# Decoder layer: attention with pooling branch, memory attention, convolutional gated feed-forward

A Trainium2 kernel in raw Bass, and a series of changes to it. Each change is traced through the code, then its result is given.

Every projection runs through a stream of weight units: the scalar engine copies a raw weight unit into `whi`, the vector engine subtracts to get `wlo`, and the tensor engine issues three matmuls per block (high by high, high by low, low by high), in most projections into `acc[t]`. The scalar engine evacuates `acc[t]`, with a norm factor applied where one is given, and most transposes pass through the `tr` and `at` banks; those in `tr` are split again into high and low parts by the scalar and vector engines. The Pool engine builds the constants and the mask and multiplies gates and gains. Cumulative semaphore counts order all of it: each unit, fill, copy and evacuation has an index, and a consumer waits for a count worked out from that index, most often the index plus one.

## The inputs

The reference program's inputs, by name, type and shape:

~~~text
x: float32 [1, 256, 2048]
mem: float32 [1, 256, 2048]
positions: int32 [1, 256]
g_mix_pre: float32 [1, 2048]
w_in: float32 [1, 2048, 6208]
g_q_a: float32 [1, 512]
w_q_b: float32 [1, 512, 3072]
g_kv_a: float32 [1, 512]
w_kv_b: float32 [1, 512, 4096]
w_attn_br: float32 [1, 2048, 2048]
w_pool_grp: float32 [1, 4, 256, 256]
pool_scale: float32 [1, 1024]
w_pool_br: float32 [1, 1024, 2048]
w_mix_out: float32 [1, 2048, 2048]
g_mix_post: float32 [1, 2048]
g_mem_pre: float32 [1, 2048]
g_mem_kv: float32 [1, 2048]
w_mem_q: float32 [1, 2048, 2048]
w_mem_kv: float32 [1, 2048, 4096]
w_mem_o: float32 [1, 2048, 2048]
g_mem_post: float32 [1, 2048]
g_ffn_pre: float32 [1, 2048]
w_ffn_in: float32 [1, 2048, 11264]
conv_w: float32 [1, 3, 11264]
conv_b: float32 [1, 11264]
w_ffn_out: float32 [1, 5632, 2048]
g_ffn_post: float32 [1, 2048]
~~~

## The kernel

This version passes the check below. Parts that the changes do not touch are left out, as marked.

~~~python
from contextlib import ExitStack
import numpy as np
import concourse.bass as bass
from concourse import mybir
ALU = mybir.AluOpType
ACT = mybir.ActivationFunctionType
AX = mybir.AxisListType
F32 = mybir.dt.float32
F32R = mybir.dt.float32r
I32 = mybir.dt.int32
P = 128
NEG = -1.0e30
THETA = 10000.0
EPS = 1e-6
WINDOWS = (2, 4, 8, 16)
RAW_SLOTS = 4
AHEAD = 4
TWO_PI_A = 6.28125
TWO_PI_B = 0.0019350051879882812
TWO_PI_C = float(2 * np.pi - TWO_PI_A - TWO_PI_B)
ROUND = 12582912.0
def hybrid_layer(nc, a, out, x3_spill):
    S, D = a["x"].shape[1:]
    TT = S // P
    KD = D // P
    QL = a["w_q_b"].shape[1]
    KL = QL // P
    NH = 16
    NOPE, ROPE, VD = 128, 64, 128
    HALF = ROPE // 2
    PW = a["w_pool_br"].shape[1]
    KP = PW // P
    DFF = a["w_ffn_out"].shape[1]
    KF = DFF // P
    NC = 512
    ND = D // NC
    NF = DFF // NC
    QPAIR = 2 * (NOPE + ROPE)
    SCALE = float((NOPE + ROPE) ** -0.5)
    MHD = D // 4
    MSCALE = float(MHD ** -0.5)
    V_LAT = 0
    V_POOLIN = V_LAT + 2 * KD // 2
    V_KPE = V_POOLIN + 2 * KD // 2
    V_GRP = V_KPE + 4
    V_YP = V_GRP + 4
    V_ATT = V_YP + ND * KP // 2
    V_YA = V_ATT + NH // 2 * 12
    V_MIX = V_YA + ND * 8
    V_MKV = V_MIX + ND * 8
    V_MQ = V_MKV + 2 * ND * 8
    V_MO = V_MQ + ND * 8
    V_FIN = V_MO + ND * 8
    V_FOUT = V_FIN + 2 * NF * 8
    N_UNITS = V_FOUT + ND * 24
    U_LAT, U_POOLIN, U_KPE, U_YP, U_ATT = 0, 2, 4, 5, 9
    U_YA = U_ATT + 3 * NH // 2
    U_MIX = U_YA + ND
    U_MKV = U_MIX + ND
    U_MQ = U_MKV + 2 * ND
    U_MO = U_MQ + ND
    U_FIN = U_MO + ND
    U_FOUT = U_FIN + 2 * NF
    T_X, T_Q, T_C, T_D, T_Y, T_O = 0, 8, 10, 12, 16, 20
    T_MRG = T_O + NH // 2
    T_MEM = T_MRG + 8
    T_X2 = T_MEM + 8
    T_MOUT = T_X2 + 8
    T_X3 = T_MOUT + 8
    A_SET, A_KPE, A_PAIR = 0, 2, 3
    A_MK = A_PAIR + 5 * NH // 2
    A_MQ = A_MK + 2 * ND
    N_X, N_Q, N_C, N_MEM, N_Y1, N_X2, N_Y2, N_X3, N_Y3 = range(9)
    G_MIX, G_MEM, G_MEMKV, G_FFN = 0, KD, 2 * KD, 3 * KD
    G_Q, G_KV, G_POOL = 4 * KD, 4 * KD + KL, 4 * KD + 2 * KL
    NG = 4 * KD + 2 * KL + KP
    def rows(name):
        return a[name][0].rearrange("(k p) n -> p k n", p=P)
    w_in, w_qb, w_kvb = rows("w_in"), rows("w_q_b"), rows("w_kv_b")
    w_grp = a["w_pool_grp"][0].rearrange("g (c p) d -> p (g c) d", p=P)
    C_Q, C_C, C_PE, C_U = 0, QL, 2 * QL, 2 * QL + ROPE
    C_GA, C_GP = C_U + PW, C_U + PW + D
# ... lines 83 to 86 left out
    def sb(scope, name, shape, dt=F32):
        return scope.enter_context(nc.sbuf_tensor(name, shape, dt))
    def sem(name):
        return ctx.enter_context(nc.semaphore(name))
# ... lines 91 to 169 left out
    bank = [ctx.enter_context(nc.psum_tensor(f"bank{i}", [P, 512], F32)) for i in range(8)]
# ... lines 171 to 200 left out
    def filled(f):
        return f + 1 if isinstance(f, int) and f < T_Y else f + 1 - 4
    def f32(ap):
        return ap.bitcast(F32)
    SQ = {}
# ... lines 206 to 231 left out
        def column(c, w, col, n=NC, kd=KD):
            for j in range(kd // 4):
                load(c + j, j, w[:, 4 * j:4 * j + 4, bass.ds(col, n)], n)
# ... lines 235 to 274 left out
    def _(pool):
        pool.memset(ident[:, :], 0.0).then_inc(pm_step, 1)
        pool.wait_ge(pm_step, 1)
        pool.affine_select(out=ident[:, :], in_=ident[:, :], compare_op=ALU.not_equal, fill=1.0, base=0,
                           pattern=[[-1, P]], channel_multiplier=1).then_inc(ident_ok, 1)
        freq = np.float32(THETA) ** (-np.arange(0, ROPE, 2, dtype=np.float32) / np.float32(ROPE))
        for j in range(HALF):
            last = pool.memset(invf[:, j:j + 1], float(freq[j]))
        last.then_inc(consts_ok, 1)
        for g, w in enumerate(WINDOWS):
            pool.memset(pm1[:, g, :], 1.0 / w)
            last = pool.memset(pm0[:, g, w - 1:S], 1.0 / w)
            for t in range(w - 1):
                last = pool.memset(pm0[:, g, t:t + 1], 1.0 / (t + 1))
        last.then_inc(pm_step, 1)
        pool.wait_ge(pm_step, 2)
        n = 2
        for g, w in enumerate(WINDOWS):
            for pm, width in ((pm0, S), (pm1, P)):
                pool.affine_select(out=pm[:, g, :], in_=pm[:, g, :], compare_op=ALU.is_ge, fill=0.0, base=0,
                                   pattern=[[1, width]], channel_multiplier=-1).then_inc(pm_step, 1)
                n += 1
                pool.wait_ge(pm_step, n)
                pool.affine_select(out=pm[:, g, :], in_=pm[:, g, :], compare_op=ALU.is_ge, fill=0.0, base=w - 1,
                                   pattern=[[-1, width]], channel_multiplier=1).then_inc(pm_step, 1)
                n += 1
                pool.wait_ge(pm_step, n)
                pool.tensor_tensor(pm[:, g, 0:P], pm[:, g, 0:P], ident[:, :], ALU.subtract).then_inc(pm_ok, 1)
        pool.memset(mask[:, :], 0.0).then_inc(pm_step, 1)
        pool.wait_ge(pm_step, n + 1)
        for b in (0, 2):
            last = pool.affine_select(out=mask[:, b * P:(b + 1) * P], in_=mask[:, b * P:(b + 1) * P],
                                      compare_op=ALU.is_ge, fill=NEG, base=0, pattern=[[-1, P]],
                                      channel_multiplier=1)
            last.then_inc(consts_ok, 1)
        with pool.Fori(0, ND) as i:
            for t in range(TT):
                pool.wait_ge(acc_out[t], U_ATT + 6 * i + 6)
                ya = bufY[:, t, bass.ds(i * NC, NC)]
                pool.tensor_tensor(ya, ya, gp_sb[:, t, :], ALU.mult).then_inc(mp_ok, 1)
        def post(n, y, gain, k):
            pool.wait_ge(gpost_in, 16 * (k + 1))
            for j in range(ND):
                for t in range(TT):
                    pool.wait_ge(sq_done, SQ[n] + 2 * j + t + 1)
                    ya = y[:, t, j * NC:(j + 1) * NC]
                    pool.tensor_tensor(ya, ya, gain[:, j * NC:(j + 1) * NC], ALU.mult).then_inc(y_gained, 1)
        post(N_Y1, bufY, gpost, 0)
        with pool.Fori(0, ND) as i:
            pool.wait_ge(acc_out[0], U_MQ + 1 + i)
            pool.wait_ge(acc_out[1], U_MQ + 1 + i)
            pool.tensor_copy(mv_sb, memv[:, :, bass.ds(i * NC, NC)]).then_inc(mv_ok, 1)
        post(N_Y2, bufY, gpost, 1)
        post(N_Y3, y3, gpost3, 2)
    @block.tensor
    def _(pe):
        def unit(v, vs, lhs, kts, n, u, first, last):
            s = vs % AHEAD
            pe.wait_ge(lo_done, v + 1)
            for t in range(TT):
                if first and not (isinstance(u, int) and u == 0):
                    pe.wait_ge(acc_out[t], u)
                for kk, k in enumerate(kts):
                    hi, lo = lhs(0, k)[:, t * P:(t + 1) * P], lhs(1, k)[:, t * P:(t + 1) * P]
                    wh, wl = whi[:, s, kk * n:(kk + 1) * n], wlo[:, s, kk * n:(kk + 1) * n]
                    f, l = first and kk == 0, last and kk == len(kts) - 1
                    pe.matmul(acc[t][:, 0:n], hi, wh, start=f, stop=False)
                    pe.matmul(acc[t][:, 0:n], hi, wl, start=False, stop=False)
                    mm = pe.matmul(acc[t][:, 0:n], lo, wh, start=False, stop=l)
                if last and t == 0:
                    mm.then_inc(acc0_ready, 1)
            mm.then_inc(w_used, 1)
        def lhsA(part_, k):
            return actA[:, part_, k, :]
        def lhsB(part_, k):
            return actB[:, part_, k, :]
        def t_wait(f):
            if not (isinstance(f, int) and f < 2):
                pe.wait_ge(t_out, f - 1)
        def t_fill(f, fs, src, k):
            t_wait(f)
            for j in range(2):
                for t in range(TT):
                    o = j * S + t * P
                    mm = pe.transpose(tr[fs % 2][:, o:o + P], src[:, t, (k + j) * P:(k + j + 1) * P], ident[:, :])
            mm.then_inc(t_filled, 1)
        def at_wait(f):
            if not (isinstance(f, int) and f < 2):
                pe.wait_ge(at_out, f - 1)
        pe.wait_ge(ident_ok, 1)
        pe.wait_ge(g_in, 16 * 7)
        pe.transpose(at[0][:, 0:NG], grow[:, :], ident[0:NG, 0:NG]).then_inc(at_filled, 1)
        pe.wait_ge(x_in[0], 16)
        t_fill(T_X, 0, bufX, 0)
# ... lines 369 to 412 left out
        for g in range(4):
# ... lines 414 to 426 left out
            mm.then_inc(w_used, 1)
        pe.wait_ge(rope_ok, 1)
        for t in range(TT):
            mm = pe.transpose(at[A_KPE % 2][0:ROPE, t * P:(t + 1) * P], kpe[:, t, :], ident[:, :])
# ... lines 431 to 437 left out
        with pe.Fori(0, NH // 4) as i:
            for m in range(2):
                v, u, f = V_ATT + 24 * i + 12 * m, U_ATT + 6 * i + 3 * m, A_PAIR + 10 * i + 5 * m
                pair, fs = 2 * i + m, A_PAIR + 5 * m
                for k in range(12):
                    if k < 2:
                        unit(v + k, k, lambda h, kt: lat[:, h, kt, :], (2 * k, 2 * k + 1), QPAIR, u, k == 0, k == 1)
                    elif k < 4:
                        unit(v + k, k, lambda h, kt: lat[:, h, KL + kt, :], (2 * k - 4, 2 * k - 3), NC, u + 1,
                             k == 2, k == 3)
                    else:
                        unit(v + k, k, lhsA, (2 * k - 8, 2 * k - 7), NC, u + 2, k == 4, k == 11)
                    if k in (5, 6):
                        h = k - 5
                        for t in range(TT):
                            pe.wait_ge(acc_out[t], u + 2)
                        at_wait(f + h)
                        if k == 6:
                            pe.wait_ge(rope_ok, pair + 2)
                            at_wait(f + 2)
                        for t in range(TT):
                            pe.transpose(at[(fs + h) % 2][:, t * P:(t + 1) * P],
                                         q_sb[:, t, h * (NOPE + ROPE):h * (NOPE + ROPE) + NOPE], ident[:, :])
                            mm = pe.transpose(at[(fs + h) % 2][:, S + t * P:S + (t + 1) * P],
                                              kv_sb[:, t, 2 * h * P:(2 * h + 1) * P], ident[:, :])
                        mm.then_inc(at_filled, 1)
                    if k == 6:
                        for h in range(2):
                            o = h * (NOPE + ROPE) + NOPE
                            for t in range(TT):
                                mm = pe.transpose(at[fs % 2][0:ROPE, h * S + t * P:h * S + (t + 1) * P],
                                                  q_sb[:, t, o:o + ROPE], ident[:, :])
                        mm.then_inc(at_filled, 1)
                    if k in (7, 8):
# ... lines 472 to 479 left out
                    if k in (9, 10):
                        h = k - 9
                        pe.wait_ge(s_norm, 4 * pair + 2 * h + 2)
                        at_wait(f + 3 + h)
                        for b in range(3):
                            mm = pe.transpose(at[(fs + 3 + h) % 2][:, b * P:(b + 1) * P],
                                              prob[:, h, b * P:(b + 1) * P], ident[:, :])
                        mm.then_inc(at_filled, 1)
                    if k == 11:
                        pe.wait_ge(at_out, f + 5)
                        t_wait(T_O + pair)
                        for h in range(2):
                            vcol = slice((2 * h + 1) * P, (2 * h + 2) * P)
# ... lines 493 to 498 left out
        def column(v, u, lhs, job):
            for k in range(8):
                unit(v + k, k, lhs, (2 * k, 2 * k + 1), NC, u, k == 0, k == 7)
                job(k)
        def nothing(k):
            pass
        def merged(n):
            def job(k):
                if k in (1, 2):
                    pe.wait_ge(mrg_ok, 2 * n + 2)
                    t_fill(T_MRG + 2 * n + k - 1, k - 1, kch, 2 * (k - 1))
            return job
        def lhs_o(h, k):
            return actB[:, h, k, :]
        def ya_column(n, job):
            for k in range(8):
                if isinstance(n, int) and n == 0 and k == 6:
                    pe.wait_ge(t_out, T_O + 8)
                unit(V_YA + 8 * n + k, k, lhs_o, (2 * k, 2 * k + 1), NC, U_YA + n, k == 0, k == 7)
                job(k)
# ... lines 519 to 529 left out
        def mem_job(k):
            if k == 0:
                pe.wait_ge(mem_in, 16)
            t_fill(T_MEM + k, k, memv, 2 * k)
# ... lines 534 to 536 left out
        def mk_job(n):
            def job(k):
                if k == 1:
                    for t in range(TT):
                        pe.wait_ge(acc_out[t], U_MKV + n + 1)
                    for b in range(2):
                        at_wait(A_MK + 2 * n + b)
                        for j in range(2):
                            for t in range(TT):
# ... lines 546 to 553 left out
        def x2_job(k):
            pe.wait_ge(res_done, 8)
            t_fill(T_X2 + k, k, bufX, 2 * k)
            mk_job(ND - 1)(k)
# ... lines 558 to 560 left out
        def mem_head(n):
            def job(k):
                if k == 0:
                    for t in range(TT):
                        pe.wait_ge(acc_out[t], U_MQ + n + 1)
                    for b in range(2):
                        at_wait(A_MQ + 2 * n + b)
                        for j in range(2):
                            for t in range(TT):
                                mm = pe.transpose(at[(A_MQ + b) % 2][:, j * S + t * P:j * S + (t + 1) * P],
                                                  mq_sb[:, t, (2 * b + j) * P:(2 * b + j + 1) * P], ident[:, :])
                        mm.then_inc(at_filled, 1)
                if k == 2:
                    pe.wait_ge(at_out, A_MQ + 2 * n + 2)
                    for t in range(TT):
                        for d in range(4):
                            mm = pe.matmul(sc[0][:, t * S:(t + 1) * S], mqT[:, d, t * P:(t + 1) * P],
                                           memk[:, 4 * n + d, :], start=(d == 0), stop=(d == 3))
                    mm.then_inc(m_filled, 1)
                if k == 4:
                    pe.wait_ge(m_norm, 2 * n + 2)
                    for b in range(2):
                        for t in range(TT):
                            mm = pe.transpose(sc[1][:, b * S + t * P:b * S + (t + 1) * P],
                                              mp_sb[:, t, b * P:(b + 1) * P], ident[:, :])
                    mm.then_inc(mpT_filled, 1)
                if k in (5, 6):
                    pe.wait_ge(mpT_out, n + 1)
                    pe.wait_ge(mv_ok, n + 1)
                    t_wait(T_MOUT + 2 * n + k - 5)
                    for j in range(2):
                        d = 2 * (k - 5) + j
                        for b in range(2):
                            mm = pe.matmul(tr[(k - 5) % 2][:, j * S:(j + 1) * S], mv_sb[:, b, d * P:(d + 1) * P],
                                           mpT[:, b, :], start=(b == 0), stop=(b == 1))
                    mm.then_inc(t_filled, 1)
            return job
# ... lines 598 to 605 left out
                pe.wait_ge(t_out, T_MOUT + 8)
            unit(V_MO + k, k, lhs_o, (2 * k, 2 * k + 1), NC, U_MO, k == 0, k == 7)
            if k != 6:
                mem_head(ND - 1)(k)
        with pe.Fori(1, ND) as n:
            column(V_MO + 8 * n, U_MO + n, lhs_o, nothing)
        def a_fill(m, i, banks, done, freed):
            for t in range(TT):
                pe.wait_ge(acc_out[t], U_FIN + 2 * i + m + 1)
            pe.wait_ge(freed, 4 * i)
            for b in range(2):
                for j in range(2):
                    for t in range(TT):
                        mm = pe.transpose(banks[b][:, j * S + t * P:j * S + (t + 1) * P],
                                          a_sb[:, m, t, (2 * b + j) * P:(2 * b + j + 1) * P], ident[:, :])
                mm.then_inc(done, 1)
        def ffn_turn(i, first):
            for k in range(16):
# ... lines 624 to 626 left out
                            pe.wait_ge(res_done, 8 + k + 4)
                        t_fill(T_X3 + k + 2, k, bufX, 2 * (k + 2))
                    pe.wait_ge(t_out, T_X3 + k + 1)
                unit(V_FIN + 16 * i + k, k, lhsA, (2 * (k % 8), 2 * (k % 8) + 1), NC, U_FIN + 2 * i + k // 8,
                     k % 8 == 0, k % 8 == 7)
                if k == 1 and not first:
                    a_fill(1, i - 1, at, ua_filled, uconv)
                if k == 9:
                    a_fill(0, i, sc, ga_filled, gconv)
        pe.wait_ge(res_done, 8 + 2)
        t_fill(T_X3, 0, bufX, 0)
        t_fill(T_X3 + 1, 1, bufX, 2)
        ffn_turn(0, True)
        with pe.Fori(1, NF) as i:
            ffn_turn(i, False)
        def lhsG(h, k):
            return gT[:, h, k, :]
        def fout(n, first):
            k0 = 0
            for k in range(24):
                kc = (2, 2, 2, 2, 2, 1)[k % 6]
                if first and k0 <= 4 * (NF - 1) < k0 + kc:
                    pe.wait_ge(f_lo, 4 * NF)
                unit(V_FOUT + 24 * n + k, k, lhsG, range(k0, k0 + kc), NC, U_FOUT + n, k == 0, k == 23)
                k0 += kc
                if first and k == 1:
                    a_fill(1, NF - 1, at, ua_filled, uconv)
        pe.wait_ge(f_lo, 4 * NF - 4)
        fout(0, True)
        with pe.Fori(1, ND) as n:
            fout(n, False)
    @block.scalar
    def _(act):
# ... lines 660 to 668 left out
        def hi_at(base, i, per, k):
            ks = base + k + AHEAD
            c = (ks // 2) % RAW_SLOTS
            if isinstance(i, int):
                v = ks + per * i
                if v < N_UNITS:
                    hi(v, v)
                return
            act.wait_ge(w_loaded[c], 32 * (ks // 8 + 1) + i * (4 * per))
            act.wait_ge(w_used, base + k + 1 + i * per)
            act.activation(whi[:, ks % AHEAD, :], raw[:, c, ks % 2, :], ACT.Copy).then_inc(hi_done, 1)
        def evac(u, v, dst, n=None, width=NC, func=ACT.Copy):
            if n is not None:
                act.wait_ge(rstd_done, n + 1)
            for t in range(TT):
                if t == 0:
                    act.wait_ge(acc0_ready, u + 1)
                else:
                    act.wait_ge(w_used, v + 1)
                scale = 1.0 if n is None else rstd[:, n, t:t + 1]
                act.activation(dst[t], acc[t][:, 0:width], func, scale=scale).then_inc(acc_out[t], 1)
        def square(n, k, src, dst=None):
            j, t = k // 2, k % 2
            if SQ[n] + k > 0:
                act.wait_ge(sq_done, SQ[n] + k)
            act.activation(sc[0][:, :], src, ACT.Square,
                           accum_out=part[:, n, t, j:j + 1] if dst is None else dst).then_inc(sq_done, 1)
        def root(n):
            act.wait_ge(var_done, n + 1)
            act.activation(std[:, n, :], var[:, n, :], ACT.Sqrt).then_inc(std_done, 1)
        def t_split(f, fs, dst, scale=None, ready=None):
            if ready is None:
                act.wait_ge(t_filled, filled(f))
            else:
                act.wait_ge(w_used, ready)
            for j in range(2):
                act.activation(dst[j], tr[fs % 2][:, j * S:(j + 1) * S], ACT.Copy,
                               scale=1.0 if scale is None else gcol[:, scale + j:scale + j + 1]).then_inc(t_hi, 1)
        def at_copy(f, fs, dst, width=512, parts=P):
            act.wait_ge(at_filled, f + 1)
            act.activation(dst, at[fs % 2][0:parts, 0:width], ACT.Copy).then_inc(at_out, 1)
        act.dma_start(crow[:, 0:3, :], a["conv_w"][0].rearrange("c (f p) -> f c p", p=P)).then_inc(c_in, 16)
        act.dma_start(crow[:, 3, :], a["conv_b"][0].rearrange("(f p) -> f p", p=P)).then_inc(c_in, 16)
# ... lines 712 to 719 left out
        for k in range(16):
# ... lines 721 to 734 left out
            if k == 5:
                act.wait_ge(ang_ok, 1)
                act.activation(sinT[:, :, :], ang[:, :, :], ACT.Sin).then_inc(trig_ok, 1)
                act.activation(cosT[:, :, :], turns[:, :, :], ACT.Sin).then_inc(trig_ok, 1)
            if k % 8 == 7:
                for t in range(TT):
# ... lines 741 to 777 left out
        with act.Fori(0, NH // 4) as i:
            for m in range(2):
                v, u, f = V_ATT + 24 * i + 12 * m, U_ATT + 6 * i + 3 * m, A_PAIR + 10 * i + 5 * m
                pair, fs = 2 * i + m, A_PAIR + 5 * m
                for k in range(12):
                    if k == 1:
                        evac(u, v + 1, [q_sb[:, t, :] for t in range(TT)], N_Q, QPAIR)
                    if k == 3:
                        evac(u + 1, v + 3, [kv_sb[:, t, :] for t in range(TT)], N_C)
                    if k == 11 and m == 0:
                        evac(u + 2, v + 11, [bufX[:, t, bass.ds(i * NC, NC)] for t in range(TT)], N_X,
                             func=ACT.Sigmoid)
                    if k == 11 and m == 1:
                        act.wait_ge(mp_ok, 2 * i)
                        evac(u + 2, v + 11, [gp_sb[:, t, :] for t in range(TT)], N_X, func=ACT.Sigmoid)
                    hi_at(V_ATT, i, 24, 12 * m + k)
                    if k == 5:
                        at_copy(f, fs, qkT[:, 0, :])
                    if k == 6:
                        at_copy(f + 1, fs + 1, qkT[:, 1, :])
                        at_copy(f + 2, fs, qpeT[:, :, :].rearrange("p h s -> p (h s)"), 512, ROPE)
                    if k in (8, 9):
                        h = k - 8
                        act.wait_ge(s_nmax, 2 * pair + h + 1)
                        for t in range(TT):
                            pr = prob[:, h, t * P:(2 * t + 1) * P]
# ... lines 804 to 809 left out
        def merged(n):
            def job(k):
                if k in (1, 2):
                    t_split(T_MRG + 2 * n + k - 1, k - 1, [actA[:, 0, 4 * n + 2 * (k - 1) + j, :] for j in range(2)])
            return job
        def nothing(k):
            pass
        def column(base, u, n, i_dst, norm, job, split=False, y=None, before=nothing):
            for k in range(8):
                before(k)
                if k == 7:
                    evac(u + n, base + 8 * n + 7, i_dst, norm)
                hi_at(base, n, 8, k)
                job(k)
                if k == 7 and y is not None:
                    for t in range(TT):
                        act.wait_ge(acc_out[t], u + n + 1)
                        act.wait_ge(sq_done, SQ[y] + 2 * n + t)
                        act.activation(sc[0][:, :], i_dst[t], ACT.Square,
                                       accum_out=part[:, y, t, bass.ds(n, 1)]).then_inc(sq_done, 1)
        def chunk(buf, n):
            return [buf[:, t, bass.ds(n * NC, NC)] for t in range(TT)]
        kch_t = [kch[:, t, :] for t in range(TT)]
        act.wait_ge(mp_ok, 2 * ND)
        column(V_YA, U_YA, 0, kch_t, None, nothing)
        act.wait_ge(t_out, T_O + 8)
        act.dma_start(memv[:, :, :], memtok).then_inc(mem_in, 16)
        with act.Fori(1, ND) as n:
            column(V_YA, U_YA, n, kch_t, None, merged(n - 1))
        def mem_squares(k):
# ... lines 840 to 847 left out
        def mem_split(k):
            if k == 0:
                root(N_MEM)
            t_split(T_MEM + k, k, [actB[:, 0, 2 * k + j, :] for j in range(2)], G_MEMKV + 2 * k)
            if k == 7:
                act.dma_start(gpost, a["g_mix_post"].broadcast_to([P, D])).then_inc(gpost_in, 16)
# ... lines 854 to 863 left out
            def job(k):
                if k == 1:
                    for b in range(2):
                        at_copy(A_MK + 2 * n + b, A_MK + b,
                                memk[:, bass.ds(4 * n + 2 * b, 2), :].rearrange("p k s -> p (k s)"))
# ... lines 869 to 872 left out
        def x2_split(k):
            if k == 0:
                root(N_X2)
            t_split(T_X2 + k, k, [actA[:, 0, 2 * k + j, :] for j in range(2)], G_MEM + 2 * k)
            mk_job(ND - 1)(k)
# ... lines 878 to 880 left out
        def mem_head(n):
            def job(k):
                if k == 0:
                    for b in range(2):
                        at_copy(A_MQ + 2 * n + b, A_MQ + b, mqT[:, 2 * b:2 * b + 2, :].rearrange("p k s -> p (k s)"))
                if k == 3:
                    act.wait_ge(m_nmax, n + 1)
                    for t in range(TT):
                        act.activation(mp_sb[:, t, :], sc[0][:, t * S:(t + 1) * S], ACT.Exp, bias=mnmax[:, t:t + 1],
                                       scale=MSCALE, accum_out=msum[:, t:t + 1]).then_inc(m_exp, 1)
                if k == 4:
                    act.wait_ge(mpT_filled, n + 1)
                    act.activation(mpT, sc[1][:, :].rearrange("p (b s) -> p b s", b=2), ACT.Copy).then_inc(mpT_out, 1)
                if k in (5, 6):
                    t_split(T_MOUT + 2 * n + k - 5, k - 5,
                            [actB[:, 0, 4 * n + 2 * (k - 5) + j, :] for j in range(2)])
            return job
# ... lines 898 to 912 left out
        def up_job(i, k):
            q = k - 1
            act.wait_ge(f_mul, 4 * i + q + 1)
            act.activation(gT[:, 0, 4 * i + q, :], cu[:, q % 2, :], ACT.Copy).then_inc(f_hi, 1)
        def ffn_turn(i, first):
            for k in range(16):
# ... lines 919 to 934 left out
                if k == 12:
                    act.wait_ge(gconv, 4 * i + 4)
                    g = cg[:, :, :].rearrange("p f s -> p (f s)")
                    act.activation(g, g, ACT.Gelu_apprx_tanh).then_inc(gelu_ok, 1)
        root(N_Y2)
        ffn_turn(0, True)
# ... lines 941 to 943 left out
        def fout(n, first):
            for k in range(24):
                if k == 23:
                    evac(U_FOUT + n, V_FOUT + 24 * n + 23, chunk(y3, n))
                if not (isinstance(n, int) and n == ND - 1 and k >= 20):
                    hi_at(V_FOUT, n, 24, k)
                if first and k == 0:
                    act.wait_ge(w_used, V_FOUT)
                    act.dma_start(x3[:, :, :], x3_spill.rearrange("(t p) d -> p t d", p=P)).then_inc(x3_in, 16)
                if first and 1 <= k < 5:
                    up_job(NF - 1, k)
                if first and k == 6:
                    act.wait_ge(ua_filled, 2 * NF)
                    act.dma_start(gpost3, a["g_ffn_post"].broadcast_to([P, D])).then_inc(gpost_in, 16)
                if k == 23:
                    for t in range(TT):
                        act.wait_ge(acc_out[t], U_FOUT + n + 1)
                        act.wait_ge(sq_done, SQ[N_Y3] + 2 * n + t)
                        act.activation(sc[0][:, :], chunk(y3, n)[t], ACT.Square,
                                       accum_out=part[:, N_Y3, t, bass.ds(n, 1)]).then_inc(sq_done, 1)
        fout(0, True)
        with act.Fori(1, ND - 1) as n:
            fout(n, False)
        fout(ND - 1, False)
        root(N_Y3)
    @block.vector
    def _(dve):
        def lo(v, vs):
            c = (vs // 2) % RAW_SLOTS
            dve.wait_ge(hi_done, v + 1)
            dve.tensor_tensor(wlo[:, vs % AHEAD, :], raw[:, c, vs % 2, :], f32(whi[:, vs % AHEAD, :]),
                              ALU.subtract).then_inc(lo_done, 1)
        def lo_at(base, i, per, k):
            v = base + k + AHEAD + i * per
            if isinstance(v, int) and v >= N_UNITS:
                return
            lo(v, base + k + AHEAD if not isinstance(v, int) else v)
        def t_split(f, fs, hi_, lo_, scale=None):
            dve.wait_ge(t_hi, 2 * f + 2)
            for j in range(2):
                src = tr[fs % 2][:, j * S:(j + 1) * S]
                if scale is None:
                    op = dve.tensor_tensor(lo_[j], src, f32(hi_[j]), ALU.subtract)
                else:
                    op = dve.scalar_tensor_tensor(out=lo_[j], in0=src, scalar=gcol[:, scale + j:scale + j + 1],
                                                  in1=f32(hi_[j]), op0=ALU.mult, op1=ALU.subtract)
            op.then_inc(t_out, 1)
        def tiles(buf, k):
            return [[buf[:, h, k + j, :] for j in range(2)] for h in range(2)]
        def norm(n, parts, width=D):
            dve.wait_ge(sq_done, SQ[n] + parts)
            dve.tensor_reduce(ssq[:, n, :], part[:, n, :, :], AX.X, ALU.add).then_inc(sum_done, 1)
            dve.wait_ge(sum_done, n + 1)
            dve.tensor_scalar(var[:, n, :], ssq[:, n, :], 1.0 / width, EPS, ALU.mult, ALU.add).then_inc(var_done, 1)
            dve.wait_ge(std_done, n + 1)
            dve.reciprocal(rstd[:, n, :], std[:, n, :]).then_inc(rstd_done, 1)
        steps = [0]
        def step(op):
            op.then_inc(rope_step, 1)
            steps[0] += 1
            dve.wait_ge(rope_step, steps[0])
        def rotate(xs, first_step, rotations):
            dve.wait_ge(rope_ok, rotations)
            for h, x in enumerate(xs):
                x1, x2 = x[:, :, 0:HALF], x[:, :, HALF:ROPE]
                dve.tensor_tensor(rope_part(h, 0), x1, cosT[:, :, :], ALU.mult)
                dve.tensor_tensor(rope_part(h, 1), x2, sinT[:, :, :], ALU.mult)
                dve.tensor_tensor(rope_part(h, 2), x2, cosT[:, :, :], ALU.mult)
                last = dve.tensor_tensor(rope_part(h, 3), x1, sinT[:, :, :], ALU.mult)
            last.then_inc(rope_step, 1)
            dve.wait_ge(rope_step, first_step + 1)
            for h, x in enumerate(xs):
                dve.tensor_tensor(x[:, :, 0:HALF], rope_part(h, 0), rope_part(h, 1), ALU.subtract)
                last = dve.tensor_tensor(x[:, :, HALF:ROPE], rope_part(h, 2), rope_part(h, 3), ALU.add)
            last.then_inc(rope_ok, 1)
        def rope_part(h, j):
            return ropet[:, j, h * TT * HALF:(h + 1) * TT * HALF].rearrange("p (t c) -> p t c", t=TT)
        dve.memset(part[:, :, :, :], 0.0).then_inc(part_zero, 1)
        dve.wait_ge(at_out, 1)
        for k in range(4):
            t_split(T_X + k, k, *tiles(actA, 2 * k), G_MIX + 2 * k)
            lo(k, k)
        for k in range(16):
# ... lines 1027 to 1029 left out
            if k == 3:
                dve.wait_ge(pos_in, 16)
                dve.wait_ge(consts_ok, 1)
                step(dve.tensor_copy(posf[:, :], pos_i[:, :]))
                for t in range(TT):
# ... lines 1035 to 1041 left out
                step(dve.scalar_tensor_tensor(out=turns[:, :, :], in0=ang[:, :, :], scalar=-1.0, in1=ang[:, :, :],
                                              op0=ALU.mult, op1=ALU.min))
                dve.tensor_scalar(turns[:, :, :], turns[:, :, :], float(np.pi / 2), None, ALU.add).then_inc(ang_ok, 1)
            if k == 4:
                norm(N_X, 8)
# ... lines 1047 to 1056 left out
        for k in range(8):
            lo_at(V_KPE, 0, 8, k)
            if k in (0, 2):
                for f in (k, k + 1):
                    t_split(T_D + f, f, *tiles(actB, 2 * f))
            if k == 3:
                dve.wait_ge(trig_ok, 2)
                for t in range(TT):
                    dve.wait_ge(acc_out[t], U_KPE + 1)
                rotate([kpe[:, :, :]], steps[0], 0)
                steps[0] += 1
            if k >= 4:
                t_split(T_Y + k - 4, k - 4, *tiles(actB, KP + 2 * (k - 4)), G_POOL + 2 * (k - 4))
        with dve.Fori(0, ND // 2) as i:
            for k in range(8):
                lo_at(V_YP, i, 8, k)
        dve.wait_ge(consts_ok, 3)
        with dve.Fori(0, NH // 4) as i:
            for m in range(2):
                u, pair = U_ATT + 6 * i + 3 * m, 2 * i + m
                def row_max(h):
                    n = 2 * pair + h
                    dve.wait_ge(s_filled, n + 1)
                    dve.tensor_tensor(prob[:, h, 0:P], sc[h][:, 0:P], mask[:, 0:P], ALU.add).then_inc(s_max, 1)
                    dve.tensor_tensor_reduce(prob[:, h, P:3 * P], sc[h][:, P:3 * P], mask[:, P:3 * P], 1.0, -3.0e38,
                                             ALU.add, ALU.max, smax[:, h, 1:2]).then_inc(s_max, 1)
                    dve.wait_ge(s_max, 3 * n + 1)
                    dve.tensor_reduce(smax[:, h, 0:1], prob[:, h, 0:P], AX.X, ALU.max).then_inc(s_max, 1)
                    dve.wait_ge(s_max, 3 * n + 3)
                    dve.tensor_scalar(nmax[:, h, :], smax[:, h, :], -SCALE, None, ALU.mult).then_inc(s_nmax, 1)
                def normalise(h):
                    n = 2 * pair + h
                    dve.wait_ge(s_exp, 2 * n + 2)
                    dve.reciprocal(rsum[:, h, :], ssum[:, h, :]).then_inc(s_rsum, 1)
                    dve.wait_ge(s_rsum, n + 1)
                    for t in range(TT):
                        o = slice(t * P, (2 * t + 1) * P)
                        dve.tensor_scalar(prob[:, h, o], prob[:, h, o], rsum[:, h, t:t + 1], None,
                                          ALU.mult).then_inc(s_norm, 1)
                for k in range(12):
                    lo_at(V_ATT, i, 24, 12 * m + k)
                    if k == 3:
                        for t in range(TT):
                            dve.wait_ge(acc_out[t], u + 1)
                        rotate([q_sb[:, :, o:o + ROPE] for o in (NOPE, 2 * NOPE + ROPE)], steps[0] + pair, pair + 1)
                    if k == 7:
                        row_max(0)
                    if k == 8:
                        row_max(1)
                        normalise(0)
                    if k == 9:
# ... lines 1108 to 1110 left out
        def column(base, n, job):
            for k in range(8):
                lo_at(base, n, 8, k)
                job(k)
        def nothing(k):
            pass
        def merge(n):
            def job(k):
                if k == 0:
                    for t in range(TT):
                        dve.wait_ge(acc_out[t], U_YA + n + 1)
                        dve.wait_ge(mp_ok, 2 * ND)
                        y, g, b = (kch[:, t, :], bufX[:, t, bass.ds(n * NC, NC)], bufY[:, t, bass.ds(n * NC, NC)])
                        dve.tensor_tensor(y, y, g, ALU.mult).then_inc(mrg_mul, 1)
                        dve.wait_ge(mrg_mul, 2 * n + t + 1)
                        dve.tensor_tensor(y, y, b, ALU.add).then_inc(mrg_ok, 1)
                if k in (1, 2):
                    t_split(T_MRG + 2 * n + k - 1, k - 1, *tiles(actA, 4 * n + 2 * (k - 1)))
# ... lines 1129 to 1133 left out
        def mem_split(k):
            if k == 0:
                norm(N_MEM, 8)
            t_split(T_MEM + k, k, *tiles(actB, 2 * k), G_MEMKV + 2 * k)
# ... lines 1138 to 1140 left out
        def residual(n, r, q, y, x, dst, gained):
            t, o = q % 2, slice(q // 2 * NC, (q // 2 + 1) * NC)
            dve.wait_ge(y_gained, gained + q + 1)
            dve.scalar_tensor_tensor(out=dst[:, t, o], in0=y[:, t, o], scalar=rstd[:, n, t:t + 1], in1=x[:, t, o],
                                     op0=ALU.mult, op1=ALU.add).then_inc(res_done, 1)
        def x2_job(k):
            if k == 0:
# ... lines 1148 to 1154 left out
        def x2_split(k):
            if k == 0:
                norm(N_X2, 8)
            t_split(T_X2 + k, k, *tiles(actA, 2 * k), G_MEM + 2 * k)
# ... lines 1159 to 1161 left out
        def mem_head(n):
            def job(k):
                if k == 2:
                    dve.wait_ge(m_filled, n + 1)
                    dve.tensor_reduce(mmax[:, :], sc[0][:, :].rearrange("p (t s) -> p t s", t=TT), AX.X,
                                      ALU.max).then_inc(m_max, 1)
                    dve.wait_ge(m_max, n + 1)
                    dve.tensor_scalar(mnmax[:, :], mmax[:, :], -MSCALE, None, ALU.mult).then_inc(m_nmax, 1)
                if k == 3:
                    dve.wait_ge(m_exp, 2 * n + 2)
                    dve.reciprocal(mrsum[:, :], msum[:, :]).then_inc(m_rsum, 1)
                    dve.wait_ge(m_rsum, n + 1)
                    for t in range(TT):
                        dve.tensor_scalar(mp_sb[:, t, :], mp_sb[:, t, :], mrsum[:, t:t + 1], None,
                                          ALU.mult).then_inc(m_norm, 1)
                if k in (5, 6):
                    t_split(T_MOUT + 2 * n + k - 5, k - 5, *tiles(actB, 4 * n + 2 * (k - 5)))
            return job
# ... lines 1180 to 1189 left out
        with dve.Fori(1, ND) as n:
            column(V_MO, n, nothing)
        def conv(src, dst, col, first_step, done):
            dve.tensor_scalar(dst, src, ccol[:, 2, bass.ds(col, 1)], ccol[:, 3, bass.ds(col, 1)], ALU.mult,
                              ALU.add).then_inc(conv_step, 1)
            dve.wait_ge(conv_step, first_step + 1)
            dve.scalar_tensor_tensor(out=dst[:, 1:S], in0=src[:, 0:S - 1], scalar=ccol[:, 1, bass.ds(col, 1)],
                                     in1=dst[:, 1:S], op0=ALU.mult, op1=ALU.add).then_inc(conv_step, 1)
            dve.wait_ge(conv_step, first_step + 2)
            dve.scalar_tensor_tensor(out=dst[:, 2:S], in0=src[:, 0:S - 2], scalar=ccol[:, 0, bass.ds(col, 1)],
                                     in1=dst[:, 2:S], op0=ALU.mult, op1=ALU.add).then_inc(done, 1)
        def up_lo(i, q):
            dve.wait_ge(f_hi, 4 * i + q + 1)
            dve.tensor_tensor(gT[:, 1, 4 * i + q, :], cu[:, q % 2, :], f32(gT[:, 0, 4 * i + q, :]),
                              ALU.subtract).then_inc(f_lo, 1)
        def up_job(i, k):
            q = k - 1
            if 0 <= q < 4:
                dve.wait_ge(ua_filled, 2 * i + q // 2 + 1)
                dve.wait_ge(f_lo, 4 * i + max(q - 1, 0))
                conv(at[q // 2][:, q % 2 * S:(q % 2 + 1) * S], cu[:, q % 2, :], 4 * i + KF + q, 16 * i + 8 + 2 * q,
                     uconv)
                dve.wait_ge(gelu_ok, i + 1)
                dve.wait_ge(uconv, 4 * i + q + 1)
                dve.tensor_tensor(cu[:, q % 2, :], cu[:, q % 2, :], cg[:, q, :], ALU.mult).then_inc(f_mul, 1)
            if 1 <= q < 5:
                up_lo(i, q - 1)
        def ffn_turn(i, first):
            for k in range(16):
# ... lines 1219 to 1228 left out
                if 9 <= k < 13:
                    q = k - 9
                    dve.wait_ge(ga_filled, 2 * i + q // 2 + 1)
                    conv(sc[q // 2][:, q % 2 * S:(q % 2 + 1) * S], cg[:, q, :], 4 * i + q, 16 * i + 2 * q, gconv)
        norm(N_Y2, 8)
# ... lines 1234 to 1239 left out
        def fout(n, first):
            for k in range(24):
                if not (isinstance(n, int) and n == ND - 1 and k >= 20):
                    lo_at(V_FOUT, n, 24, k)
                if first and 1 <= k < 6:
                    up_job(NF - 1, k)
# ... lines 1246 to 1249 left out
        norm(N_Y3, 8)
        dve.wait_ge(rstd_done, N_Y3 + 1)
        dve.wait_ge(x3_in, 16)
        for q in range(8):
            residual(N_Y3, 0, q, y3, x3, y3, 16)
    ctx.close()
_INS = ["x", "mem", "positions", "g_mix_pre", "w_in", "g_q_a", "w_q_b", "g_kv_a", "w_kv_b", "w_attn_br",
        "w_pool_grp", "pool_scale", "w_pool_br", "w_mix_out", "g_mix_post", "g_mem_pre", "g_mem_kv", "w_mem_q",
        "w_mem_kv", "w_mem_o", "g_mem_post", "g_ffn_pre", "w_ffn_in", "conv_w", "conv_b", "w_ffn_out", "g_ffn_post"]
def kernel(**inputs):
# ... lines 1260 to 1263 left out
    for name in _INS:
        v = np.ascontiguousarray(inputs[name])
        arrays[f"in_{name}"] = v
        aps[name] = nc.dram_tensor(f"in_{name}", v.shape, mybir.dt.from_np(v.dtype), kind="ExternalInput").ap()
    shape = inputs["x"].shape
    out = nc.dram_tensor("out_x", shape, F32, kind="ExternalOutput").ap()
    spill = nc.dram_tensor("x3_spill", shape[1:], F32, kind="Internal").ap()
# ... lines 1271 to 1274 left out
~~~

## The check

Each version is built for the chip and then run in the instruction-level simulator with its race detector on. The run must end, and the outputs must be finite and agree with the reference within bounds. A version can fail by a data race (a PSUM bank conflict among them), a semaphore race, a deadlock, NaN or inf, wrong values, a read of memory that it has not written, or a refusal by the build. The simulator fills memory that was never written with NaN and refuses most reads of bytes that still belong to an earlier tile.

## Change 1, to the kernel above

~~~diff
--- before.py
+++ after.py
@@ -300,8 +300,8 @@
                 n += 1
                 pool.wait_ge(pm_step, n)
                 pool.tensor_tensor(pm[:, g, 0:P], pm[:, g, 0:P], ident[:, :], ALU.subtract).then_inc(pm_ok, 1)
-        pool.memset(mask[:, :], 0.0).then_inc(pm_step, 1)
-        pool.wait_ge(pm_step, n + 1)
+        pool.memset(mask[:, :], 0.0).then_inc(mp_ok, 1)
+        pool.wait_ge(mp_ok, 1)
         for b in (0, 2):
             last = pool.affine_select(out=mask[:, b * P:(b + 1) * P], in_=mask[:, b * P:(b + 1) * P],
                                       compare_op=ALU.is_ge, fill=NEG, base=0, pattern=[[-1, P]],
@@ -609,10 +609,11 @@
                 mem_head(ND - 1)(k)
         with pe.Fori(1, ND) as n:
             column(V_MO + 8 * n, U_MO + n, lhs_o, nothing)
-        def a_fill(m, i, banks, done, freed):
+        def a_fill(m, i, banks, done):
             for t in range(TT):
                 pe.wait_ge(acc_out[t], U_FIN + 2 * i + m + 1)
-            pe.wait_ge(freed, 4 * i)
+            if m == 1 or not isinstance(i, int) or i > 0:
+                pe.wait_ge(gconv, 4 * i + 4 * m)
             for b in range(2):
                 for j in range(2):
                     for t in range(TT):
@@ -630,9 +631,9 @@
                 unit(V_FIN + 16 * i + k, k, lhsA, (2 * (k % 8), 2 * (k % 8) + 1), NC, U_FIN + 2 * i + k // 8,
                      k % 8 == 0, k % 8 == 7)
                 if k == 1 and not first:
-                    a_fill(1, i - 1, at, ua_filled, uconv)
+                    a_fill(1, i - 1, at, ua_filled)
                 if k == 9:
-                    a_fill(0, i, sc, ga_filled, gconv)
+                    a_fill(0, i, sc, ga_filled)
         pe.wait_ge(res_done, 8 + 2)
         t_fill(T_X3, 0, bufX, 0)
         t_fill(T_X3 + 1, 1, bufX, 2)
@@ -650,7 +651,7 @@
                 unit(V_FOUT + 24 * n + k, k, lhsG, range(k0, k0 + kc), NC, U_FOUT + n, k == 0, k == 23)
                 k0 += kc
                 if first and k == 1:
-                    a_fill(1, NF - 1, at, ua_filled, uconv)
+                    a_fill(1, NF - 1, at, ua_filled)
         pe.wait_ge(f_lo, 4 * NF - 4)
         fout(0, True)
         with pe.Fori(1, ND) as n:
@@ -788,7 +789,7 @@
                         evac(u + 2, v + 11, [bufX[:, t, bass.ds(i * NC, NC)] for t in range(TT)], N_X,
                              func=ACT.Sigmoid)
                     if k == 11 and m == 1:
-                        act.wait_ge(mp_ok, 2 * i)
+                        act.wait_ge(mp_ok, 2 * i + 1)
                         evac(u + 2, v + 11, [gp_sb[:, t, :] for t in range(TT)], N_X, func=ACT.Sigmoid)
                     hi_at(V_ATT, i, 24, 12 * m + k)
                     if k == 5:
@@ -1003,7 +1004,8 @@
             steps[0] += 1
             dve.wait_ge(rope_step, steps[0])
         def rotate(xs, first_step, rotations):
-            dve.wait_ge(rope_ok, rotations)
+            if not isinstance(rotations, int):
+                dve.wait_ge(rope_ok, rotations)
             for h, x in enumerate(xs):
                 x1, x2 = x[:, :, 0:HALF], x[:, :, HALF:ROPE]
                 dve.tensor_tensor(rope_part(h, 0), x1, cosT[:, :, :], ALU.mult)
@@ -1070,7 +1072,7 @@
         with dve.Fori(0, ND // 2) as i:
             for k in range(8):
                 lo_at(V_YP, i, 8, k)
-        dve.wait_ge(consts_ok, 3)
+        dve.wait_ge(consts_ok, 2)
         with dve.Fori(0, NH // 4) as i:
             for m in range(2):
                 u, pair = U_ATT + 6 * i + 3 * m, 2 * i + m
@@ -1119,7 +1121,7 @@
                 if k == 0:
                     for t in range(TT):
                         dve.wait_ge(acc_out[t], U_YA + n + 1)
-                        dve.wait_ge(mp_ok, 2 * ND)
+                        dve.wait_ge(mp_ok, 2 * ND + 1)
                         y, g, b = (kch[:, t, :], bufX[:, t, bass.ds(n * NC, NC)], bufY[:, t, bass.ds(n * NC, NC)])
                         dve.tensor_tensor(y, y, g, ALU.mult).then_inc(mrg_mul, 1)
                         dve.wait_ge(mrg_mul, 2 * n + t + 1)
@@ -1206,10 +1208,12 @@
             q = k - 1
             if 0 <= q < 4:
                 dve.wait_ge(ua_filled, 2 * i + q // 2 + 1)
-                dve.wait_ge(f_lo, 4 * i + max(q - 1, 0))
+                if q < 2:
+                    dve.wait_ge(gelu_ok, i + 1)
+                else:
+                    dve.wait_ge(f_lo, 4 * i + q - 1)
                 conv(at[q // 2][:, q % 2 * S:(q % 2 + 1) * S], cu[:, q % 2, :], 4 * i + KF + q, 16 * i + 8 + 2 * q,
                      uconv)
-                dve.wait_ge(gelu_ok, i + 1)
                 dve.wait_ge(uconv, 4 * i + q + 1)
                 dve.tensor_tensor(cu[:, q % 2, :], cu[:, q % 2, :], cg[:, q, :], ALU.mult).then_inc(f_mul, 1)
             if 1 <= q < 5:
~~~

The change moves the mask memset's increment to mp_ok, raises two mp_ok waits, lowers the consts_ok wait to 2, and re-bases waits in a_fill, rotate and up_job. Two things are to be checked: whether consts_ok at 2 implies that every mask block row_max reads is written, and whether each mp_ok wait, in attention, before V_YA and in merge, still covers the multiplies it stood for.

`consts_ok` is raised three times on the Pool queue: once by the last `invf` memset and once in each trip of `for b in (0, 2)`, since `last.then_inc(consts_ok, 1)` stands inside that loop. Count 2 is reached when the `affine_select` on `mask[:, 0:128]` completes; the one on `mask[:, 256:384]` brings 3. After `dve.wait_ge(consts_ok, 2)`, `row_max(0)` of the first pair reads `mask[:, P:3 * P]`, columns 128 to 383. Its other wait, `s_filled`, concerns the scores in `sc[h]`. Nothing orders the read of columns 256 to 383 behind the second `affine_select`.

`mp_ok` now gets one increment from the memset, then two per Pool turn. `2 * i + 1` in attention and `2 * ND + 1` in `merge` count it in. The wait before `V_YA` stays at `2 * ND`, one multiply short; whether that matters to the evacuation behind it turns on where `kch` lies, which the printed lines do not show, while `merge`, which reads the product in `bufY`, has its own wait. None of these waits stands between the second `affine_select` and the first pair's `row_max(0)`, so the read of `mask` is a data race.

Verdict: it fails with a data race.

Result: the version failed with a data race.

~~~text
RaceCondition: Single-core race (core 0)
READ(mask) without proper synchronization with prior op WRITE(mask) which is Pool instruction #100, but this READ is only synchronized with Pool instructions through #99.
Prior Instruction I-1006 :  PL TensorScalarAffineSelect out=[dt.float32@mask_set+256:[[384, 128], [1, 128]]] in=[R[Pool_val_-246811958_1007], dt.float32@mask_set+256:[[384, 128], [1, 128]]] base=0 pattern=[[-1, 128]] channel_multiplier=1 compare_op=AluOpType.is_ge fill_value=nan  update:S[consts_ok]++1
[cut]
~~~

## Change 2, to the kernel above

~~~diff
--- before.py
+++ after.py
@@ -452,9 +452,6 @@
                         for t in range(TT):
                             pe.wait_ge(acc_out[t], u + 2)
                         at_wait(f + h)
-                        if k == 6:
-                            pe.wait_ge(rope_ok, pair + 2)
-                            at_wait(f + 2)
                         for t in range(TT):
                             pe.transpose(at[(fs + h) % 2][:, t * P:(t + 1) * P],
                                          q_sb[:, t, h * (NOPE + ROPE):h * (NOPE + ROPE) + NOPE], ident[:, :])
@@ -462,6 +459,8 @@
                                               kv_sb[:, t, 2 * h * P:(2 * h + 1) * P], ident[:, :])
                         mm.then_inc(at_filled, 1)
                     if k == 6:
+                        pe.wait_ge(rope_ok, pair + 2)
+                        at_wait(f + 2)
                         for h in range(2):
                             o = h * (NOPE + ROPE) + NOPE
                             for t in range(TT):
~~~

The change moves the waits on rope_ok and at_wait(f + 2) from before the k == 6 head transposes to just before the rope-column transposes. Two things are to be checked: whether the q_sb and kv_sb columns read by the head transposes are disjoint from those rotate writes, and whether at[fs % 2] has been copied out before the rope-column transposes write it.

At k == 6 the head index is 1. The head transposes read `q_sb` columns 192 to 319 and `kv_sb` columns 256 to 383. `rotate` works on `q_sb[:, :, o:o + ROPE]` with o = 128 and 320, so it writes columns 128 to 191 and 320 to 383, and it never names `kv_sb`. The ranges are disjoint. The head transposes need the two evacuations, and `pe.wait_ge(acc_out[t], u + 2)` still stands before them. The wait for `rope_ok` at pair + 2, which this pair's rotation brings, still precedes the transposes of the rotated columns.

`at_wait(f + 2)` waits for `at_out` at f + 1, which the copy of fill f out of `at[fs % 2]` brings. It still precedes the rope-column transposes, the next writes to that bank. The head transposes in between write `at[(fs + 1) % 2]`, the other bank, under their own `at_wait(f + 1)`. Both waits moved later in the same queue and no wait was added, so the tensor engine holds nothing back longer than before and no new circle of waits closes.

Verdict: it passes the check.

Result: the version passed the check.

## Change 3, on top of change 2

~~~diff
--- before.py
+++ after.py
@@ -688,8 +688,6 @@
                 act.activation(dst[t], acc[t][:, 0:width], func, scale=scale).then_inc(acc_out[t], 1)
         def square(n, k, src, dst=None):
             j, t = k // 2, k % 2
-            if SQ[n] + k > 0:
-                act.wait_ge(sq_done, SQ[n] + k)
             act.activation(sc[0][:, :], src, ACT.Square,
                            accum_out=part[:, n, t, j:j + 1] if dst is None else dst).then_inc(sq_done, 1)
         def root(n):
@@ -823,7 +821,6 @@
                 if k == 7 and y is not None:
                     for t in range(TT):
                         act.wait_ge(acc_out[t], u + n + 1)
-                        act.wait_ge(sq_done, SQ[y] + 2 * n + t)
                         act.activation(sc[0][:, :], i_dst[t], ACT.Square,
                                        accum_out=part[:, y, t, bass.ds(n, 1)]).then_inc(sq_done, 1)
         def chunk(buf, n):
@@ -957,7 +954,6 @@
                 if k == 23:
                     for t in range(TT):
                         act.wait_ge(acc_out[t], U_FOUT + n + 1)
-                        act.wait_ge(sq_done, SQ[N_Y3] + 2 * n + t)
                         act.activation(sc[0][:, :], chunk(y3, n)[t], ACT.Square,
                                        accum_out=part[:, N_Y3, t, bass.ds(n, 1)]).then_inc(sq_done, 1)
         fout(0, True)
@@ -978,8 +974,8 @@
                 return
             lo(v, base + k + AHEAD if not isinstance(v, int) else v)
         def t_split(f, fs, hi_, lo_, scale=None):
-            dve.wait_ge(t_hi, 2 * f + 2)
             for j in range(2):
+                dve.wait_ge(t_hi, 2 * f + j + 1)
                 src = tr[fs % 2][:, j * S:(j + 1) * S]
                 if scale is None:
                     op = dve.tensor_tensor(lo_[j], src, f32(hi_[j]), ALU.subtract)
@@ -1001,22 +997,16 @@
             op.then_inc(rope_step, 1)
             steps[0] += 1
             dve.wait_ge(rope_step, steps[0])
-        def rotate(xs, first_step, rotations):
-            dve.wait_ge(rope_ok, rotations)
-            for h, x in enumerate(xs):
-                x1, x2 = x[:, :, 0:HALF], x[:, :, HALF:ROPE]
-                dve.tensor_tensor(rope_part(h, 0), x1, cosT[:, :, :], ALU.mult)
-                dve.tensor_tensor(rope_part(h, 1), x2, sinT[:, :, :], ALU.mult)
-                dve.tensor_tensor(rope_part(h, 2), x2, cosT[:, :, :], ALU.mult)
-                last = dve.tensor_tensor(rope_part(h, 3), x1, sinT[:, :, :], ALU.mult)
-            last.then_inc(rope_step, 1)
+        def rotate(x, first_step):
+            x1, x2 = x[:, :, 0:HALF], x[:, :, HALF:ROPE]
+            r = [ropet[:, j, 0:TT * HALF].rearrange("p (t c) -> p t c", t=TT) for j in range(4)]
+            dve.tensor_tensor(r[0], x1, cosT[:, :, :], ALU.mult)
+            dve.tensor_tensor(r[1], x2, sinT[:, :, :], ALU.mult)
+            dve.tensor_tensor(r[2], x2, cosT[:, :, :], ALU.mult)
+            dve.tensor_tensor(r[3], x1, sinT[:, :, :], ALU.mult).then_inc(rope_step, 1)
             dve.wait_ge(rope_step, first_step + 1)
-            for h, x in enumerate(xs):
-                dve.tensor_tensor(x[:, :, 0:HALF], rope_part(h, 0), rope_part(h, 1), ALU.subtract)
-                last = dve.tensor_tensor(x[:, :, HALF:ROPE], rope_part(h, 2), rope_part(h, 3), ALU.add)
-            last.then_inc(rope_ok, 1)
-        def rope_part(h, j):
-            return ropet[:, j, h * TT * HALF:(h + 1) * TT * HALF].rearrange("p (t c) -> p t c", t=TT)
+            dve.tensor_tensor(x1, r[0], r[1], ALU.subtract)
+            return dve.tensor_tensor(x2, r[2], r[3], ALU.add)
         dve.memset(part[:, :, :, :], 0.0).then_inc(part_zero, 1)
         dve.wait_ge(at_out, 1)
         for k in range(4):
@@ -1062,26 +1052,25 @@
                 dve.wait_ge(trig_ok, 2)
                 for t in range(TT):
                     dve.wait_ge(acc_out[t], U_KPE + 1)
-                rotate([kpe[:, :, :]], steps[0], 0)
+                rotate(kpe[:, :, :], steps[0]).then_inc(rope_ok, 1)
                 steps[0] += 1
             if k >= 4:
                 t_split(T_Y + k - 4, k - 4, *tiles(actB, KP + 2 * (k - 4)), G_POOL + 2 * (k - 4))
         with dve.Fori(0, ND // 2) as i:
             for k in range(8):
                 lo_at(V_YP, i, 8, k)
-        dve.wait_ge(consts_ok, 3)
+        dve.wait_ge(consts_ok, 2)
         with dve.Fori(0, NH // 4) as i:
             for m in range(2):
                 u, pair = U_ATT + 6 * i + 3 * m, 2 * i + m
                 def row_max(h):
                     n = 2 * pair + h
                     dve.wait_ge(s_filled, n + 1)
-                    dve.tensor_tensor(prob[:, h, 0:P], sc[h][:, 0:P], mask[:, 0:P], ALU.add).then_inc(s_max, 1)
-                    dve.tensor_tensor_reduce(prob[:, h, P:3 * P], sc[h][:, P:3 * P], mask[:, P:3 * P], 1.0, -3.0e38,
-                                             ALU.add, ALU.max, smax[:, h, 1:2]).then_inc(s_max, 1)
-                    dve.wait_ge(s_max, 3 * n + 1)
-                    dve.tensor_reduce(smax[:, h, 0:1], prob[:, h, 0:P], AX.X, ALU.max).then_inc(s_max, 1)
-                    dve.wait_ge(s_max, 3 * n + 3)
+                    for t in range(TT):
+                        o = slice(t * P, (2 * t + 1) * P)
+                        dve.tensor_tensor_reduce(prob[:, h, o], sc[h][:, o], mask[:, o], 1.0, -3.0e38, ALU.add,
+                                                 ALU.max, smax[:, h, t:t + 1]).then_inc(s_max, 1)
+                    dve.wait_ge(s_max, 2 * n + 2)
                     dve.tensor_scalar(nmax[:, h, :], smax[:, h, :], -SCALE, None, ALU.mult).then_inc(s_nmax, 1)
                 def normalise(h):
                     n = 2 * pair + h
@@ -1097,7 +1086,10 @@
                     if k == 3:
                         for t in range(TT):
                             dve.wait_ge(acc_out[t], u + 1)
-                        rotate([q_sb[:, :, o:o + ROPE] for o in (NOPE, 2 * NOPE + ROPE)], steps[0] + pair, pair + 1)
+                        for h in range(2):
+                            o = h * (NOPE + ROPE) + NOPE
+                            last = rotate(q_sb[:, :, o:o + ROPE], steps[0] + 4 * i + 2 * m + h)
+                        last.then_inc(rope_ok, 1)
                     if k == 7:
                         row_max(0)
                     if k == 8:
@@ -1205,7 +1197,6 @@
             q = k - 1
             if 0 <= q < 4:
                 dve.wait_ge(ua_filled, 2 * i + q // 2 + 1)
-                dve.wait_ge(f_lo, 4 * i + max(q - 1, 0))
                 conv(at[q // 2][:, q % 2 * S:(q % 2 + 1) * S], cu[:, q % 2, :], 4 * i + KF + q, 16 * i + 8 + 2 * q,
                      uconv)
                 dve.wait_ge(gelu_ok, i + 1)
~~~

The change drops sq_done and f_lo waits, waits on t_hi per half, rotates heads one at a time through one ropet region, reduces each score slice directly, and lowers the consts_ok wait to 2. Two things are to be checked: whether the first head's reads of ropet precede the second head's writes, and whether consts_ok at 2 implies that all of mask is written before row_max.

In the attention loop both heads now use `ropet[:, j, 0:TT * HALF]`. The wait on `rope_step` covers the four multiplies of one head; head 0's subtract and add carry no increment, so no wait separates their reads from head 1's writes. As for the mask, `consts_ok` is raised by `invf` and by two `affine_select`s, so 2 leaves `mask[:, 256:384]` open, and `row_max` reads it at t = 1. Both pairs are left unordered, but the vector queue meets another such pair before that loop.

Right after `dve.wait_ge(at_out, 1)` it runs `t_split(T_X + k, ...)`. The scalar `t_split` reads `tr[fs % 2]` columns 0 to 255, then 256 to 511, raising `t_hi` once each. For f = 0 the version it starts from waited for 2; now j = 0 passes at 1, while the scalar engine may be reading the second half. Those 512 fp32 columns are one 2 KiB bank. The page "PSUM — Partial Sum Buffer" of the Trainium skill forbids two engines in one bank and quadrant at once, reads of disjoint columns included. Nothing orders these two reads.

Verdict: it fails with a data race.

Result: the version failed with a data race.

~~~text
PsumBankConflict: PSUM bank conflict (core 0): DVE READ(bank2) and the earlier Activation READ(bank2) both use PSUM bank 2, partitions 0-31, and nothing orders them: the earlier instruction is Activation instruction #6 and engine DVE is only synchronized with Activation instructions through #5. Two engines may not access one 2048-byte PSUM bank within the same 32-partition quadrant at the same time, reads included and whether or not their bytes overlap (here partitions 0-127 on Activation and 0-127 on DVE): the bank is one single-ported RAM per partition and the hardware does not arbitrate. On trn2 the NEFF runs to completion and NRT reports TRAINIUM_NC_ERROR_TYPE_PSUM_COLLISION (NRT_EXEC_COMPLETED_WITH_ERR, code 1004), a colliding read can return corrupted data and a colliding Activation or DVE write is mostly dropped; measured for every pairing of a PE write, an Activation read or write and a DVE read or write in one block, clean across quadrants and across banks. Order the two with a semaphore wait, or put them on different banks. (neuron-cc's scheduler fences such pairs, in a pass concourse does not run; Tile serializes the accesses to each PSUM bank.)
[cut]
~~~

## Change 4, to the kernel above

~~~diff
--- before.py
+++ after.py
@@ -300,8 +300,8 @@
                 n += 1
                 pool.wait_ge(pm_step, n)
                 pool.tensor_tensor(pm[:, g, 0:P], pm[:, g, 0:P], ident[:, :], ALU.subtract).then_inc(pm_ok, 1)
-        pool.memset(mask[:, :], 0.0).then_inc(pm_step, 1)
-        pool.wait_ge(pm_step, n + 1)
+        pool.memset(mask[:, :], 0.0).then_inc(mp_ok, 1)
+        pool.wait_ge(mp_ok, 1)
         for b in (0, 2):
             last = pool.affine_select(out=mask[:, b * P:(b + 1) * P], in_=mask[:, b * P:(b + 1) * P],
                                       compare_op=ALU.is_ge, fill=NEG, base=0, pattern=[[-1, P]],
@@ -609,10 +609,11 @@
                 mem_head(ND - 1)(k)
         with pe.Fori(1, ND) as n:
             column(V_MO + 8 * n, U_MO + n, lhs_o, nothing)
-        def a_fill(m, i, banks, done, freed):
+        def a_fill(m, i, banks, done):
             for t in range(TT):
                 pe.wait_ge(acc_out[t], U_FIN + 2 * i + m + 1)
-            pe.wait_ge(freed, 4 * i)
+            if m == 1 or not isinstance(i, int) or i > 0:
+                pe.wait_ge(gconv, 4 * i + 4 * m)
             for b in range(2):
                 for j in range(2):
                     for t in range(TT):
@@ -630,9 +631,9 @@
                 unit(V_FIN + 16 * i + k, k, lhsA, (2 * (k % 8), 2 * (k % 8) + 1), NC, U_FIN + 2 * i + k // 8,
                      k % 8 == 0, k % 8 == 7)
                 if k == 1 and not first:
-                    a_fill(1, i - 1, at, ua_filled, uconv)
+                    a_fill(1, i - 1, at, ua_filled)
                 if k == 9:
-                    a_fill(0, i, sc, ga_filled, gconv)
+                    a_fill(0, i, sc, ga_filled)
         pe.wait_ge(res_done, 8 + 2)
         t_fill(T_X3, 0, bufX, 0)
         t_fill(T_X3 + 1, 1, bufX, 2)
@@ -650,7 +651,7 @@
                 unit(V_FOUT + 24 * n + k, k, lhsG, range(k0, k0 + kc), NC, U_FOUT + n, k == 0, k == 23)
                 k0 += kc
                 if first and k == 1:
-                    a_fill(1, NF - 1, at, ua_filled, uconv)
+                    a_fill(1, NF - 1, at, ua_filled)
         pe.wait_ge(f_lo, 4 * NF - 4)
         fout(0, True)
         with pe.Fori(1, ND) as n:
@@ -830,7 +831,7 @@
         def chunk(buf, n):
             return [buf[:, t, bass.ds(n * NC, NC)] for t in range(TT)]
         kch_t = [kch[:, t, :] for t in range(TT)]
-        act.wait_ge(mp_ok, 2 * ND)
+        act.wait_ge(mp_ok, 2 * ND + 1)
         column(V_YA, U_YA, 0, kch_t, None, nothing)
         act.wait_ge(t_out, T_O + 8)
         act.dma_start(memv[:, :, :], memtok).then_inc(mem_in, 16)
@@ -1003,7 +1004,8 @@
             steps[0] += 1
             dve.wait_ge(rope_step, steps[0])
         def rotate(xs, first_step, rotations):
-            dve.wait_ge(rope_ok, rotations)
+            if not isinstance(rotations, int):
+                dve.wait_ge(rope_ok, rotations)
             for h, x in enumerate(xs):
                 x1, x2 = x[:, :, 0:HALF], x[:, :, HALF:ROPE]
                 dve.tensor_tensor(rope_part(h, 0), x1, cosT[:, :, :], ALU.mult)
@@ -1119,7 +1121,7 @@
                 if k == 0:
                     for t in range(TT):
                         dve.wait_ge(acc_out[t], U_YA + n + 1)
-                        dve.wait_ge(mp_ok, 2 * ND)
+                        dve.wait_ge(mp_ok, 2 * ND + 1)
                         y, g, b = (kch[:, t, :], bufX[:, t, bass.ds(n * NC, NC)], bufY[:, t, bass.ds(n * NC, NC)])
                         dve.tensor_tensor(y, y, g, ALU.mult).then_inc(mrg_mul, 1)
                         dve.wait_ge(mrg_mul, 2 * n + t + 1)
@@ -1206,10 +1208,12 @@
             q = k - 1
             if 0 <= q < 4:
                 dve.wait_ge(ua_filled, 2 * i + q // 2 + 1)
-                dve.wait_ge(f_lo, 4 * i + max(q - 1, 0))
+                if q < 2:
+                    dve.wait_ge(gelu_ok, i + 1)
+                else:
+                    dve.wait_ge(f_lo, 4 * i + q - 1)
                 conv(at[q // 2][:, q % 2 * S:(q % 2 + 1) * S], cu[:, q % 2, :], 4 * i + KF + q, 16 * i + 8 + 2 * q,
                      uconv)
-                dve.wait_ge(gelu_ok, i + 1)
                 dve.wait_ge(uconv, 4 * i + q + 1)
                 dve.tensor_tensor(cu[:, q % 2, :], cu[:, q % 2, :], cg[:, q, :], ALU.mult).then_inc(f_mul, 1)
             if 1 <= q < 5:
~~~

The change moves the mask memset's increment to mp_ok, raises the mp_ok waits before V_YA and in merge, and re-bases waits in a_fill, rotate and up_job. Two things are to be checked: whether the attention loop's wait on mp_ok at 2 * i covers all earlier reads of gp_sb before evac overwrites it, and whether gconv in a_fill implies that the at banks have been read.

`mp_ok` now gets one increment from the mask memset, and the Pool loop then adds two per turn, one from each multiply that reads `gp_sb[:, t, :]`. The attention loop still waits for `2 * i`. At i = 1, m = 1 that is 2, met by the memset and the turn-0 multiply of t = 0. `evac` then writes both `gp_sb[:, 0, :]` and `gp_sb[:, 1, :]`; its own waits, `rstd_done`, `acc0_ready` and `w_used`, count norms and matmuls. The turn-0 multiply of t = 1 may still be reading `gp_sb[:, 1, :]`, and no wait holds the overwrite behind it. The waits raised to `2 * ND + 1` come only after the loop.

In `conv`, `conv_step` rises by two per call. The last gate conv of turn i waits for 16 * i + 8; gates of turns 0 to i give 8 * i + 8, so the other 8 * i come from the up convs of earlier turns. `up_job` stops on `uconv` after each of those, so `gconv` at 4 * i + 4 implies the `at` banks were read. That place holds; the race on `gp_sb` stands.

Verdict: it fails with a data race.

Result: the version failed with a data race.

~~~text
RaceCondition: Single-core race (core 0)
WRITE(gp_sb) without proper synchronization with prior op READ(gp_sb) which is Pool instruction #102, but this WRITE is only synchronized with Pool instructions through #101.
Prior Instruction I-1027 :  PL TensorTensor out=[dt.float32@bufY_set:R[Pool_tmp_1032][[4096, 128], [1, 512]]] in=[dt.float32@bufY_set:R[Pool_tmp_1032][[4096, 128], [1, 512]], dt.float32@gp_sb_set+512:[[1024, 128], [1, 512]]] op=AluOpType.mult  update:S[mp_ok]++1
Current Instruction I-6164 : ACT Activation wait:S[w_used]>=R[Activation_tmp_6161] out=[dt.float32@gp_sb_set+512:[[1024, 128], [1, 512]]] in=[dt.float32@bank1_set:[[512, 128], [1, 512]], 0, dt.float32@rstd_set+1:[[18, 128], [1, 1]], 0] func=ActivationFunctionType.Sigmoid  update:S[acc1_out]++1
~~~

## Change 5, to the kernel above

~~~diff
--- before.py
+++ after.py
@@ -824,7 +824,6 @@
                 if k == 7 and y is not None:
                     for t in range(TT):
                         act.wait_ge(acc_out[t], u + n + 1)
-                        act.wait_ge(sq_done, SQ[y] + 2 * n + t)
                         act.activation(sc[0][:, :], i_dst[t], ACT.Square,
                                        accum_out=part[:, y, t, bass.ds(n, 1)]).then_inc(sq_done, 1)
         def chunk(buf, n):
~~~

The change removes, from the scalar engine's column, the wait on sq_done before each Square activation that follows an evacuation. Two things are to be checked: whether successive Square writes to sc[0] stay ordered without that wait, and whether the sq_done counts awaited by norm and post still imply that the matching part columns are written and the chunk has been read.

Each Square in `column` writes all of `sc[0]`. The removed count, `SQ[y] + 2 * n + t`, is the number of Squares before this one, so that line held each Square behind its predecessor. What remains is `act.wait_ge(acc_out[t], u + n + 1)`, raised by the evacuation of tile t. `evac` issues both evacuations, then come `hi_at` and `job(k)`, then the two Squares. For t = 0 the wait reaches back only to tile 0's evacuation, so a Square issued in `job(k)` is not covered. For t = 1 it reaches tile 1's evacuation, issued before the Square of t = 0. So these consecutive writes of `sc[0]` have no wait that orders one behind the completion of the other.

The increments are unchanged, one per Square on its completion, and `norm` and `post` wait for the same totals, so the counts for `part` and the chunk still add up. No printed line reads the squares back from `sc[0]`, so the order of these scratch writes among themselves changes no value that a printed line uses. The race detector still refuses two such unordered writes to the same columns of one buffer.

Verdict: it fails with a data race.

Result: the version failed with a data race.

~~~text
RaceCondition: Single-core race (core 0)
WRITE(bank4) without proper synchronization with prior op WRITE(bank4) which is Activation instruction #449, but this WRITE is only synchronized with Activation instructions through #446.
Prior Instruction I-6380 : ACT Activation wait:S[sq_done]>=19 out=[dt.float32@bank4_set:[[512, 128], [1, 512]], dt.float32@part_set+31:[[72, 128], [1, 1]]] in=[dt.float32@memv_set+3584:[[4096, 128], [1, 512]], 0, 1, 0] func=ActivationFunctionType.Square  update:S[sq_done]++1
Current Instruction I-6382 : ACT Activation wait:S[acc0_out]>=38 out=[dt.float32@bank4_set:[[512, 128], [1, 512]], dt.float32@part_set+32:[[72, 128], [1, 1]]] in=[dt.float32@bufY_set:[[4096, 128], [1, 512]], 0, 1, 0] func=ActivationFunctionType.Square  update:S[sq_done]++1
~~~
